# A change to a kernel

A Trainium2 kernel in raw Bass. Each change is traced through the code before it is run; then its result is given, and at the end why.

## The inputs

From the reference program:

~~~python
D_MODEL = 1024
BATCH = 1
SEQ = 1024
DEPTH = 1
DEC_BATCH = 8
DEC_SEQ = 1
PAST_LEN = 8192
PAGE_SIZE = 128
POOL_WIDTH = D_MODEL // 4
POOL_WINDOWS = (2, 4, 8, 16)
N_POOL_GROUPS = len(POOL_WINDOWS)
POOL_GROUP = POOL_WIDTH // N_POOL_GROUPS
POOL_BUF = max(POOL_WINDOWS) - 1
SCONV_WIDTH = (D_MODEL - POOL_WIDTH) // 2
CONF_WIDTH = D_MODEL - POOL_WIDTH - SCONV_WIDTH
HEAD_DIM = 64
SCONV_K = 3
CONF_K = 31
D_FF = 4 * D_MODEL
IN_SPLITS = tuple(np.cumsum([POOL_WIDTH, SCONV_WIDTH, SCONV_WIDTH, SCONV_WIDTH, CONF_WIDTH]).tolist())
IN_COLS = POOL_WIDTH + 3 * SCONV_WIDTH + 2 * CONF_WIDTH
N_MOD = 6
EPS = 1e-6
kernel_name = "hybrid_pool_shortconv_conformer_decoder_step"
_drawn_inputs = setup_inputs
def setup_inputs(seed: int = 0) -> dict:
    key = jax.random.key(seed)
    ks = jax.random.split(key, 24)
    f32 = jnp.float32
    nrm = lambda k, s, sc: (jax.random.normal(k, s, f32) * sc)
    D = D_MODEL
    return {
        "x_prompt": nrm(ks[0], (BATCH, SEQ, D), 1.0),
        "x_sample": nrm(ks[1], (DEC_BATCH, DEC_SEQ, D), 1.0),
        "c_prompt": nrm(ks[2], (BATCH, D), 1.0),
        "c_sample": nrm(ks[3], (DEC_BATCH, D), 1.0),
        "state_pool": nrm(ks[4], (DEPTH, DEC_BATCH, POOL_BUF, POOL_WIDTH), 1.0),
        "state_sconv": nrm(ks[5], (DEPTH, DEC_BATCH, SCONV_K - 1, SCONV_WIDTH), 1.0),
        "state_conf": nrm(ks[6], (DEPTH, DEC_BATCH, CONF_K - 1, CONF_WIDTH), 0.5),
        "w_ada": nrm(ks[7], (DEPTH, D, N_MOD * D), 0.5 * D ** -0.5),
        "b_ada": nrm(ks[8], (DEPTH, N_MOD * D), 0.01),
        "norm1_g": 1.0 + nrm(ks[9], (DEPTH, D), 0.02),
        "norm2_g": 1.0 + nrm(ks[10], (DEPTH, D), 0.02),
        "w_in": nrm(ks[11], (DEPTH, D, IN_COLS), D ** -0.5),
        "pool_w": nrm(ks[12], (DEPTH, N_POOL_GROUPS, POOL_GROUP, POOL_GROUP), POOL_GROUP ** -0.5),
        "pool_scale": 1.0 + nrm(ks[13], (DEPTH, POOL_WIDTH), 0.1),
        "sconv_w": nrm(ks[14], (DEPTH, SCONV_K, SCONV_WIDTH), SCONV_K ** -0.5),
        "conf_w": nrm(ks[15], (DEPTH, CONF_K, CONF_WIDTH), CONF_K ** -0.5),
        "conf_b": nrm(ks[16], (DEPTH, CONF_WIDTH), 0.01),
        "conf_ln_g": 1.0 + nrm(ks[17], (DEPTH, CONF_WIDTH), 0.02),
        "conf_ln_b": nrm(ks[18], (DEPTH, CONF_WIDTH), 0.01),
        "w_out": nrm(ks[19], (DEPTH, D, D), D ** -0.5),
        "w_ff1": nrm(ks[20], (DEPTH, D, D_FF), D ** -0.5),
        "w_ff2": nrm(ks[21], (DEPTH, D_FF, D), D_FF ** -0.5),
        "final_g": 1.0 + nrm(ks[22], (D,), 0.02),
    }
def setup_inputs(seed=0):
    import zlib
    import numpy as np
    out = dict(_drawn_inputs(seed))
    spreads = {}
    factors = {'b_ada': 3.001,
     'norm2_g': 6.242,
     'pool_scale': 3.806,
     'conf_b': 8.0,
     'conf_ln_g': 8.0,
     'conf_ln_b': 8.0,
     'final_g': 2.817}
    for name, (base, spread) in spreads.items():
        noise = np.random.default_rng([zlib.crc32(name.encode()), seed]).standard_normal(out[name].shape)
        drawn = base * np.exp(spread * noise) if base else spread * noise
        out[name] = __import__('jax').numpy.asarray(drawn.astype(out[name].dtype))
    for name, factor in factors.items():
        out[name] = (out[name] * factor).astype(out[name].dtype)
    return out
~~~

## The kernel

This version passes the check below. Parts that the changes do not touch are left out, as marked.

~~~python
from contextlib import ExitStack
import concourse.bass as bass
from concourse import mybir
F32 = mybir.dt.float32
F32R = mybir.dt.float32r
ALU = mybir.AluOpType
ACT = mybir.ActivationFunctionType
AX_X = mybir.AxisListType.X
P = 128
D = 1024
T = 1024
S = 8
N = T + S
NT = 3
TW = N // NT
KD = D // P
R = 1 + S
EPS = 1e-6
POOL_C, CONV_C = 2, 3
WINDOWS = (2, 4, 8, 16)
PBUF = 15
SK = 3
CK = 31
FF_C = 32
FG = 4
PAD = 16
MROUNDS = 3
MC = 6 * KD // MROUNDS
# ... lines 29 to 84 left out
HT = 262
CW = 2 * HT
QT = 258
# ... lines 88 to 94 left out
OPND = 2 * NP * CW
OPND_AT = (OPND, 2 * OPND, 3 * OPND, 0)
# ... lines 97 to 100 left out
FFW_AT = 4 * OPND
# ... lines 102 to 104 left out
RAW_AT = FFW_AT
# ... lines 106 to 109 left out
BANK_X, BANK_Y, BANK_V = (4, 2), 0, 6
# ... lines 111 to 113 left out
ROW_OF = (6, 7, 0, 1, 4, 5, 2, 3)
# ... lines 115 to 125 left out
PART_BANKS = [4, 5, 0, 2, 3, 6, 7, 4] + [(5, 0, 4)[i % 3] for i in range(3 * KD)]
# ... lines 127 to 172 left out
def decoder_trunk(nc, x_prompt, x_sample, c_prompt, c_sample, state_pool, state_sconv, state_conf,
# ... lines 174 to 177 left out
    def sb(name, shape, dt=F32, scope=ctx):
        return scope.enter_context(nc.sbuf_tensor(name, shape, dt))
    def sem(name):
        return ctx.enter_context(nc.semaphore(name))
    with ctx:
# ... lines 183 to 188 left out
        def span(at, n):
            i = (at >= bounds[1]) + (at >= bounds[2])
            return plain[i][:, at - bounds[i]:at - bounds[i] + n]
# ... lines 192 to 196 left out
        wraw = slots(span(SLOT_AT, 6 * 1024))[:, :, 0, :]
        whi = slots(rounded(SLOT_AT, 6 * 1024))[:, :, 1, :].rearrange("p s (k n) -> p s k n", n=P)
        wlo = slots(rounded(SLOT_AT, 6 * 1024))[:, :, 2, :].rearrange("p s (k n) -> p s k n", n=P)
        work = [span(WORK_AT, PAD + N), span(WORK_AT + PAD + N, PAD + N), span(6 * N, PAD + N)]
        wk = [w[:, PAD:] for w in work]
# ... lines 202 to 208 stand in the diff
        A2 = sb("A2", [P, KD, R])
        pw = misc[:, 0:256].rearrange("p (c n) -> p c n", c=POOL_C)
        last_cols = misc[:, 256:512].rearrange("p (a n) -> p a n", a=2)
        past_pool = misc[:, 512:528].rearrange("p (c n) -> p c n", c=POOL_C)
        past_sconv = misc[:, 528:552].rearrange("p (c n) -> p c n", c=CONV_C)
        past_conf = misc[:, 552:576].rearrange("p (c n) -> p c n", c=CONV_C)
# ... lines 215 to 217 left out
        xs = sb("xs", [P, KD, S])
        gate_s = sb("gate_s", [P, KD, S])
        hs = sb("hs", [P, KD, S])
        sample_sq = sb("sample_sq", [P, S])
        small = sb("small", [P, KD, S])
        sumsq = sb("sumsq", [P, R])
        rstd = sb("rstd", [P, R])
        b_adaT = vecT[:, 0:48]
        n1T, n2T = vecT[:, 48:56], vecT[:, 56:64]
# ... lines 227 to 239 stand in the diff
        st_sconv = span(rest + 10 * P, 3 * P)[0:S * (SK - 1)]
        def rows_of(ap):
# ... lines 242 to 244 left out
        glu = rows_of(span(0, CONV_C * N))
        dc = rows_of(span(CONV_C * N, CONV_C * N))
        yc_hi = rows_of(rounded(0, CONV_C * N))
# ... lines 248 to 279 left out
        y_rows = xT[:].rearrange("p k (q n) -> p k q n", n=QT)
# ... lines 281 to 301 left out
        def x_back(d):
            at = OPND_AT[2 + d % 4 // 2] + d % 2 * NP * CW
            return span(at, T)
# ... lines 305 to 311 stand in the diff
        acc = banks[:, 0:6, :].rearrange("p (a b) n -> p a b n", a=2)
        modps = banks[:, 6, :]
        tps = banks[:, 7, :]
# ... lines 315 to 317 left out
        vec_loaded = sem("vec_loaded")
# ... lines 319 to 332 left out
        tps_read = sem("tps_read")
# ... lines 334 to 338 left out
        xsq_ready = sem("xsq_ready")
        sq_used = sem("sq_used")
# ... lines 341 to 344 left out
        ms_ready = sem("ms_ready")
        root_ready = sem("root_ready")
# ... lines 347 to 370 left out
        x_updated = sem("x_updated")
# ... lines 372 to 410 left out
        part_read = sem("part_read")
# ... lines 412 to 414 left out
        rows_full = sem("rows_full")
        sumsq_ready = sem("sumsq_ready")
        out_ready = sem("out_ready")
        gain_loaded = sem("gain_loaded")
        y_stored = [sem(f"y_stored{i}") for i in range(2)]
# ... lines 420 to 425 stand in the diff
            if u < 2:
                engine.wait_ge(wlo_cut, u + 1)
# ... lines 428 to 437 left out
        def pair(ap):
            return ap.rearrange("p (t w) -> p t w", t=2)
# ... lines 440 to 457 left out
        def _(sp):
# ... lines 459 to 465 left out
            def load_ada(q):
# ... lines 467 to 469 left out
                if q < KD:
                    for m in range(2):
                        sp.dma_start(dst.rearrange("p (k m n) -> p k m n", k=KD, m=2)[:, :, m, :],
                                     w_ada[0, :, m * D + q * P:m * D + (q + 1) * P].rearrange("(k p) n -> p k n", p=P)
# ... lines 474 to 476 left out
                    sp.dma_start(dst, w_ada[0, k * P:(k + 1) * P, b * 2048:(b + 1) * 2048]
                                 ).then_inc(ada_loaded[q % ADA_SLOTS], 16)
# ... lines 479 to 488 stand in the diff
                          ).then_inc(vec_loaded, 16)
            load_ada(0)
# ... lines 491 to 498 left out
            for u in range(2, U_FF):
# ... lines 500 to 504 left out
                if UNITS[u][0] == ("p1", 4):
                    sp.wait_ge(states_ready, 1)
                    for j in range(POOL_C):
                        r, cols = 23 * j, slice(j * P, (j + 1) * P)
                        sp.dma_start(np_pool[0, 0, :, cols], states_out[r:r + PBUF, 0, :]).then_inc(new_stored, 16)
                        sp.dma_start(ns_pool[0, :, PBUF - 1, cols], states_out[r + PBUF:r + 23, 0, :]
                                     ).then_inc(new_stored, 16)
                    for j in range(CONV_C):
                        r, cols = 46 + 10 * j, slice(j * P, (j + 1) * P)
                        sp.dma_start(np_sconv[0, 0, :, cols], states_out[r:r + 2, 0, :]).then_inc(new_stored, 16)
# ... lines 515 to 517 left out
                        sp.dma_start(np_conf[0, 0, :, cols], states_out[r:r + CK - 1, 1, :]).then_inc(new_stored, 16)
# ... lines 519 to 622 left out
            for d in range(4, KD):
                return_x(d)
            sp.wait_ge(split_lo, lows_before(UP + 2 * GROUPS) + 2)
# ... lines 626 to 634 stand in the diff
        def _(pool):
            nc.gpsimd.memset(crow[:], 0.0).then_inc(crow_cleared, 1)
            made = 0
            def const(ins):
                nonlocal made
                made += 1
                ins.then_inc(const_ready, 1)
                return made
            const(nc.gpsimd.memset(ones[:], 1.0))
            pool.wait_ge(const_ready, const(nc.gpsimd.memset(ident[:], 0.0)))
            const(nc.gpsimd.affine_select(out=ident[:], in_=ident[:], compare_op=ALU.not_equal, fill=1.0,
                                          base=0, pattern=[[-1, P]], channel_multiplier=1))
# ... lines 647 to 652 stand in the diff
                half = slice(64 * (g % 2), 64 * (g % 2) + 64)
                pool.wait_ge(const_ready, const(nc.gpsimd.memset(head_rc[half, g // 2, :], 1.0 / w)))
                for t in range(w - 1):
                    const(nc.gpsimd.memset(head_rc[half, g // 2, t:t + 1], 1.0 / (t + 1)))
# ... lines 657 to 676 left out
            def link(ins):
                nonlocal links
                links += 1
                ins.then_inc(porder, 1)
                pool.wait_ge(porder, links)
# ... lines 682 to 721 left out
            def low_split(unit, g):
                pool.wait_ge(split_hi, high_at(unit, g))
                out, src, hi = split_of(g, 1), split_source(unit, g), split_of(g, 0).bitcast(F32)
                for b in range(0, HALF_N[g] // P, 4):
                    ins = nc.gpsimd.tensor_tensor(out[:, b:b + 4], src[:, b:b + 4], hi[:, b:b + 4], ALU.subtract)
                ins.then_inc(split_lo, 1)
# ... lines 728 to 732 left out
            for j in range(FG):
                pool.wait_ge(split_hi, 4 * last + j + 1)
                src = raw_of(last + j // 2).rearrange("p (f j) m n -> p f j (m n)", f=FG)[:, :, j % 2, :]
                out = late_split(j, 1).rearrange("p (f m) n -> p f (m n)", f=FG)
                hi = late_split(j, 0).bitcast(F32).rearrange("p (f m) n -> p f (m n)", f=FG)
# ... lines 738 to 743 stand in the diff
            act.dma_start(crow[0:1, :], c_prompt).then_inc(c_loaded, 16)
            act.dma_start(crow[1:R, :], c_sample).then_inc(c_loaded, 16)
            act.dma_start(xsrow[:], x_sample.rearrange("s a d -> (s a) d")).then_inc(xs_loaded, 16)
            def row_sum(i, rows, src):
                if i:
                    act.wait_ge(sumsq_ready, i)
                nc.scalar.activation(wk[1][rows, 0:D], src, ACT.Square, accum_out=sumsq[rows, i:i + 1]
# ... lines 751 to 760 left out
            def high(u, slot, n, nth, prev_chunk):
# ... lines 762 to 764 left out
                nc.scalar.activation(whi[:, slot, 0:n, :].rearrange("p k n -> p (k n)"),
                                     wraw[:, slot, 0:n * P], ACT.Copy).then_inc(whi_ready, 1)
                if 2 <= u < U_FF - 2:
                    nc.scalar.activation(wlo[:, slot, 0:n, :].rearrange("p k n -> p (k n)"),
                                         wraw[:, slot, 0:n * P], ACT.Copy, scale=-1.0).then_inc(wneg_ready, 1)
# ... lines 770 to 772 left out
            def root(n):
                act.wait_ge(ms_ready, n)
                nc.scalar.activation(rstd[:], rstd[:], ACT.Sqrt).then_inc(root_ready, 1)
# ... lines 776 to 782 left out
            def h_high(k):
                act.wait_ge(hpre_ready, k + 1)
                nc.scalar.activation(hhi[:, k, 0:T], wk[1 + k % 2][:, 0:T], ACT.Identity,
                                     bias=modT[:, k, 0:1]).then_inc(hhi_ready, 1)
            def cols_to_rows(k):
# ... lines 788 to 790 left out
                nc.scalar.activation(mod_part(k), modps[:, 0:2 * P], ACT.Copy).then_inc(mod_rows, 1)
            def cols_bias(k):
                act.wait_ge(tps_full, 2 + k)
                for m in range(2):
                    j = m * KD + k
                    nc.scalar.activation(modT[:, j, :], tps[:, 32 * m:32 * m + R], ACT.Identity,
                                         bias=b_adaT[:, j:j + 1]).then_inc(cols_biased, 1)
# ... lines 798 to 800 left out
            nc.scalar.activation(dc[:, :, 0:256], chunk_of(m)[:, :, 0:256], ACT.Copy).then_inc(st_copied, 1)
# ... lines 802 to 806 left out
            act.wait_ge(tps_read, 3)
# ... lines 808 to 819 left out
            def ya_high(c):
                n = CHUNK_AT[("ya", c)]
                act.wait_ge(psum_full, n + 1)
                nc.scalar.activation(tiled(yab_hi[:, c, :]), flat(chunk_of(n)), ACT.Copy,
                                     scale=pscaleT[:, c:c + 1]).then_inc(yhi_ready, 1)
            for u in range(UNIT_AT[("p2", 0)]):
# ... lines 826 to 833 left out
                if kind == "p1" and c == 5:
                    for j in range(CONV_C):
# ... lines 836 to 838 left out
                        nc.scalar.activation(wk[1 + j % 2][:], dc[:, j, :], ACT.Sigmoid,
                                             bias=lbT[:, j:j + 1]).then_inc(lsig_ready, 1)
# ... lines 841 to 848 left out
                if kind == "gg" and c == 2:
                    act.dma_start(ns_pool[0, :, 0:PBUF - 1, :], state_pool[0, :, 1:PBUF, :]).then_inc(old_stored, 16)
                    act.dma_start(ns_sconv[0, :, 0:SK - 2, :], state_sconv[0, :, 1:SK - 1, :]).then_inc(old_stored, 16)
                    act.dma_start(ns_conf[0, :, 0:CK - 2, :], state_conf[0, :, 1:CK - 1, :]).then_inc(old_stored, 16)
                if kind == "u":
                    act.wait_ge(psum_full, n + 1)
                    nc.scalar.activation(last_cols[:, 0, 23 * c:23 * c + 23],
                                         chunk_of(n)[:, 2, TW - 23:TW], ACT.Copy).then_inc(last_u, 1)
                    if c == 1:
                        act.wait_ge(pool_ready, 1)
                    nc.scalar.activation(tiled(wk[c]), ps, ACT.Copy).then_inc(u_ready, 1)
# ... lines 860 to 862 left out
                if kind == "v":
# ... lines 864 to 868 left out
                    nc.scalar.activation(tiled(wk[0]), ps, ACT.Copy).then_inc(v_ready, 1)
# ... lines 870 to 872 left out
                if kind == "gb":
                    act.wait_ge(yb_ready, c + 1)
                    nc.scalar.activation(yab_hi[:, POOL_C + c, :], wk[0][:], ACT.Copy).then_inc(yhi_ready, 1)
                if kind == "p1" and c == 5:
                    for j in range(CONV_C):
                        act.wait_ge(silu_ready, j + 1)
                        nc.scalar.activation(yc_hi[:, j, :], dc[:, j, :], ACT.Copy).then_inc(yhi_ready, 1)
            def oper_high(i, p):
                src = {0: (2 * i, 0), 1: (2 * i + 1, 0), 6: (2 * i + 1, 1)}.get(p)
                if src is None:
# ... lines 883 to 886 left out
                    src, scale = mix_tile(i, p), 1.0
                else:
                    d, half = src
                    act.wait_ge(freed_v, FREED_V[CHUNK_AT[("p2", d)]])
                    src, scale = xT[:, d, half * 512:half * 512 + 512], A2[:, d, 0:1]
# ... lines 892 to 898 left out
            def ext_high_of(n):
# ... lines 900 to 905 left out
                nc.scalar.activation(out, src, ACT.Copy).then_inc(ext_high, 1)
# ... lines 907 to 912 left out
            def high_split(unit, g):
# ... lines 914 to 930 left out
                nc.scalar.activation(split_of(g, 0), src, ACT.Copy).then_inc(split_hi, 1)
                if unit == 0 and g == 3:
                    nc.scalar.activation(split_of(g, 1), src, ACT.Copy, scale=-1.0).then_inc(first_lo_neg, 1)
            raw0 = raw_of(0).rearrange("p (i h) m n -> p i h m n", h=2)
            def first_copy(nth):
# ... lines 936 to 939 left out
                elif nth == 2:
                    nc.scalar.activation(mixed[:, 1], raw0[:, :, 1, 1, :], ACT.Copy).then_inc(first_neg, 1)
                else:
                    act.wait_ge(first_sum[1], 16)
                    low_made(act, U_FF - 1)
                    nc.scalar.activation(mixed[:, 2], mixed[:, 1], ACT.Copy, scale=-1.0).then_inc(first_neg, 1)
# ... lines 946 to 998 left out
            def activate(unit, n):
# ... lines 1000 to 1004 left out
                nc.scalar.activation(tile[:, :, 0:QT], tile[:, :, 0:QT], ACT.Square).then_inc(hid_ready, 1)
            def queue_high(n):
                act.wait_ge(stage_loaded[stage_of(n)], stage_loads(n))
                act.wait_ge(product_made, queue_free(n))
                nc.scalar.activation(queue_piece(n, 0), stage(n), ACT.Copy).then_inc(queue_hi, 1)
# ... lines 1010 to 1036 left out
            nc.scalar.activation(rb[:, :, 1, 258:HT], banks[:, BANK_X[0], 0:S].rearrange("p (h s) -> p h s", h=2),
                                 ACT.Copy).then_inc(rb_ready, 1)
            nc.scalar.activation(rb[:, 1, :, 0:256], banks[:, BANK_X[0] + 1, :].rearrange("p (t n) -> p t n", t=2),
                                 ACT.Copy).then_inc(rb_ready, 1)
            act.wait_ge(spread_full, 2 * (NT - 1) + 2)
            nc.scalar.activation(rb[:, 0, :, 0:256], banks[:, BANK_X[0], :].rearrange("p (t n) -> p t n", t=2),
                                 ACT.Copy).then_inc(rb_ready, 1)
# ... lines 1044 to 1091 left out
            for g in range(GROUPS):
# ... lines 1093 to 1113 left out
                    high_split(unit + 2, 2)
                    high_split(unit + 2, 3)
                else:
# ... lines 1117 to 1125 stand in the diff
                    if d >= 3:
                        act.wait_ge(tail_summed, q * (KD - 2) + d - 2)
                    elif q >= 2:
                        act.wait_ge(sq_used, 1 + q)
                    nc.scalar.activation(tail_square(q, 0 if d == 0 else 1 + d % 2), y(d)[:, q, 0:256], ACT.Square
                                         ).then_inc(tail_squared, 1)
# ... lines 1132 to 1137 stand in the diff
        def _(dve):
            links = 0
            def link(ins):
                nonlocal links
                links += 1
                ins.then_inc(order, 1)
                dve.wait_ge(order, links)
# ... lines 1145 to 1156 left out
            def mean_squares(n, src, width):
                for rows, cols in ((slice(0, P), slice(0, KD)), (slice(0, S), slice(KD, R))):
                    ins = nc.vector.tensor_scalar(rstd[rows, cols], src[rows, cols], 1.0 / width, EPS,
# ... lines 1160 to 1162 left out
                    else:
                        ins.then_inc(ms_ready, 1)
            def diagonals(n, dst):
                dve.wait_ge(root_ready, n)
                link(nc.vector.reciprocal(rstd[:], rstd[:]))
                link(nc.vector.tensor_scalar(dst[:, T:N], ident[:, 0:S], rstd[:, KD:R], None, ALU.mult))
                for i0, i1 in ((0, 3), (3, 6), (6, KD)):
                    nc.vector.tensor_tensor(dst[:, i0 * P:i1 * P].rearrange("p (i n) -> p i n", n=P),
                                            ident[:].unsqueeze(1).broadcast_to([P, i1 - i0, P]),
                                            rstd[:, i0:i1].unsqueeze(2).broadcast_to([P, i1 - i0, P]), ALU.mult
                                            ).then_inc(diag_ready, 1)
            dve.wait_ge(sumsq_ready, R)
# ... lines 1175 to 1182 stand in the diff
            dve.wait_ge(psum_full, m + 1)
            dve.wait_ge(st_copied, 2)
            nc.vector.tensor_copy(xT[:, :, T:N], chunk_of(m)[:, 2, 376:376 + KD * S]
# ... lines 1186 to 1189 left out
            def mod_finish(b):
# ... lines 1191 to 1193 left out
                bias = b_adaT[:, b * MC:(b + 1) * MC].rearrange("p (j q) -> p j q", q=4)
                for j in range(4):
                    ins = nc.vector.tensor_tensor(dst[:, j], src[:, j],
                                                  bias[:, j].unsqueeze(2).broadcast_to([P, 4, R]), ALU.add)
                    if j < 3:
                        ins.then_inc(order, 1)
                ins.then_inc(mod_ready, 1)
# ... lines 1201 to 1240 left out
            for g, w in enumerate(WINDOWS):
                half, c = slice(64 * (g % 2), 64 * (g % 2) + 64), g // 2
                rows = st[half, c, 256:256 + S * PBUF].rearrange("p (b t) -> p b t", b=S)
                ins = nc.vector.tensor_reduce(past_pool[half, c, :], rows[:, :, PBUF - (w - 1):PBUF], AX_X, ALU.add)
# ... lines 1245 to 1247 left out
            def convolve(count):
                nonlocal done
                for c, s in steps[done:done + count]:
                    if s == 0:
                        dve.wait_ge(glu_ready, c + 1)
                        tap = 3 * (CK - 1) + c
                        ins = nc.vector.tensor_scalar(dc[:, c, :], glu[:, c, :], tapT[:, tap:tap + 1],
                                                      cbT[:, c:c + 1], ALU.mult, ALU.add)
                    else:
                        dve.wait_ge(conv_step, done)
                        if s < CK:
                            tap = 3 * (CK - 1 - s) + c
                            ins = nc.vector.scalar_tensor_tensor(dc[:, c, s:T], glu[:, c, 0:T - s],
                                                                 tapT[:, tap:tap + 1], dc[:, c, s:T],
                                                                 ALU.mult, ALU.add)
                        else:
                            ins = nc.vector.tensor_tensor(dc[:, c, T:N], dc[:, c, T:N], past_conf[:, c, :], ALU.add)
                    ins.then_inc(conv_step, 1)
                    done += 1
            def pooled(c):
# ... lines 1268 to 1286 left out
                for hf, s in ((0, low), (1, high_)):
# ... lines 1288 to 1291 left out
                    ins = nc.vector.scalar_tensor_tensor(u[p, 2 * PAD:], s[p, 2 * PAD:], 1.0 / w, u[p, 2 * PAD:],
# ... lines 1293 to 1295 left out
                    else:
                        ins.then_inc(pool_ready, 1)
# ... lines 1298 to 1303 left out
            def residual(n, d, gate):
# ... lines 1305 to 1311 left out
                nc.vector.tensor_copy(gate_s[:, d, :], ps[:, 2, w2:TW]).then_inc(freed_v, 1)
# ... lines 1313 to 1315 left out
            def residual_sample(out, wait_copy, updated):
                dve.wait_ge(freed_v, wait_copy)
                nc.vector.tensor_tensor(small[:], gate_s[:], modT[:, 2 * KD:3 * KD, 1:R], ALU.mult
                                        ).then_inc(x_updated, 1)
                dve.wait_ge(x_updated, updated - 1)
                nc.vector.tensor_tensor(out, xT[:, :, T:N], small[:], ALU.add).then_inc(x_updated, 1)
            for u in range(UNIT_AT[("p2", 0)]):
# ... lines 1323 to 1383 left out
                if kind == "p1":
# ... lines 1385 to 1390 left out
                    if c == LN_ROOT:
                        dve.wait_ge(sq_used, 1)
# ... lines 1393 to 1434 left out
            def mix(i, p):
                d, half, scale, prior = {2: (2 * i + 1, 1, 2 * i + 1, 4), 3: (2 * i, 0, 2 * i, 2),
# ... lines 1437 to 1446 left out
            def oper_low(i, p):
# ... lines 1448 to 1451 left out
                if src is None:
                    ins = nc.vector.tensor_tensor(out, two(mix_tile(i, p)), hi, ALU.subtract)
                else:
                    d, half = src
                    ins = nc.vector.scalar_tensor_tensor(out, two(xT[:, d, half * 512:half * 512 + 512]),
# ... lines 1457 to 1588 left out
            def add_c(unit, c, bank, p, nth):
# ... lines 1590 to 1592 left out
                nc.vector.tensor_tensor(tile, tile, banks[:, bank:bank + 2, 0:HT], ALU.add).then_inc(c_added, 1)
# ... lines 1594 to 1653 left out
            dve.wait_ge(sq_used, 2)
# ... lines 1655 to 1657 left out
            nc.vector.tensor_scalar(rstd[0:S, KD:R], banks[0:S, BANK_X[0], KD:R], 1.0 / D, EPS, ALU.mult, ALU.add
                                    ).then_inc(ms_ready, 1)
# ... lines 1660 to 1710 left out
            def gather(w, n):
# ... lines 1712 to 1716 left out
                bank = (BANK_X[jj], BANK_Y, BANK_X[jj], BANK_V, BANK_X[jj], BANK_V, BANK_X[jj])[p]
# ... lines 1718 to 1760 left out
            def part(q, d):
# ... lines 1762 to 1766 left out
                nc.vector.scalar_tensor_tensor(out, ps[:, 0:256], modT[:, 5 * KD + d, 0:1], out, ALU.mult, ALU.add
                                               ).then_inc(part_added, 1)
                nc.vector.tensor_copy(gate_s[:, d, 2 * q:2 * q + 2], ps[:, 256:QT]).then_inc(part_read, 1)
            def add_part(q, d):
                dve.wait_ge(tail_squared, q * KD + d + 1)
                if d > 1:
# ... lines 1773 to 1799 stand in the diff
                    if q == 0 and d in (1, 2, 3):
                        rejoin(4 + d)
# ... lines 1802 to 1809 stand in the diff
                        dve.wait_ge(gain_loaded, 16)
# ... lines 1811 to 1834 stand in the diff
                if n < 0:
                    return
# ... lines 1837 to 1841 left out
                elif name == "lnmean":
                    pe.wait_ge(centred, CONV_C)
                elif name == "lnvar":
                    pe.wait_ge(ln_scaled, CONV_C)
# ... lines 1846 to 1886 left out
            def token_sums(out, rows, first, last):
                for i in range(KD):
                    ins = nc.tensor.matmul(out[:, i:i + 1], rows[:, i * P:(i + 1) * P], ones[:, 0:1],
                                           start=(first and i == 0), stop=last, skip_group_check=True)
                return ins
            def sample_sums(out, rows, stop):
                return nc.tensor.matmul(out[0:S, KD:R], rows, ones[:, 0:1], start=False, stop=stop,
                                        skip_group_check=True)
            def spread(n, m, t):
# ... lines 1896 to 1898 left out
                nc.tensor.matmul(chunk_of(m)[:, t, 0:TW], ones[:], wk[1][:, t * TW:(t + 1) * TW],
                                 start=True, stop=True).then_inc(psum_full if t == NT - 1 else spread_full, 1)
            pe.wait_ge(const_ready, 3)
            for i in range(KD):
                n = CHUNK_AT[("x", i)]
                pe.wait_ge(x_loaded[i], 16)
                freed(n - 2)
                for k in range(KD):
# ... lines 1907 to 1915 stand in the diff
                                           ident[0:32, 0:32])
            last.then_inc(tps_full, 1)
# ... lines 1918 to 1922 left out
            for c in range(CONV_C):
                cols = slice(c * P, (c + 1) * P)
# ... lines 1925 to 1983 left out
            for u in range(U_FF):
# ... lines 1985 to 1994 left out
                if u == 0:
                    pe.wait_ge(quarters_ready, 1)
                    pe.wait_ge(tps_read, 3)
# ... lines 1998 to 2036 left out
                if kind == "gb" and c == 2:
                    pe.wait_ge(mod_ready, 2)
                    pe.wait_ge(last_u, 2)
                    pe.wait_ge(last_v, 2 * CONV_C)
# ... lines 2041 to 2051 left out
                if kind == "p1" and c == LN_ROOT - 1:
                    pe.wait_ge(states_ready, 1)
                    for j in (0, 2):
                        pe.wait_ge(sq_added, 1) if j == 0 else pe.wait_ge(sq_ready, CONV_C)
                        token_sums(tps, wk[j], j == 0, j == 2)
                        last = sample_sums(tps, wk[j][:, T:N], j == 2)
                    last.then_inc(sq_used, 1)
# ... lines 2059 to 2090 left out
            token_sums(banks[:, x1 + 1, :], xT[:, 1, :], False, True).then_inc(two_summed, 1)
# ... lines 2092 to 2111 left out
            def hidden_sums():
# ... lines 2113 to 2115 left out
                pe.wait_ge(xsq_ready, 1)
                sample_sums(banks[:, x0, :], sample_sq[:], True).then_inc(sq_used, 1)
            def hidden_spread(tail):
                if tail:
                    pe.wait_ge(ms_ready, 3)
# ... lines 2121 to 2160 left out
            def down(w, n):
# ... lines 2162 to 2167 left out
                bank = (BANK_X[jj], BANK_Y, BANK_X[jj], BANK_V, BANK_X[jj], BANK_V, BANK_X[jj])[p]
# ... lines 2169 to 2192 left out
            def part(q, d):
                i, half, t = q * KD + d, q // 2, q % 2
                j, dd = divmod(d, 2)
                bank, before = PART_BANKS[i], part_before(i)
                if before >= 0:
                    pe.wait_ge(part_read, before + 1)
# ... lines 2199 to 2205 left out
                for b in range(FG):
                    for w, x in ((0, 0), (0, 1), (1, 0)):
                        src = halves(piece(2 + half, x, 3 + b))[:, t, 0:QT]
                        last = nc.tensor.matmul(banks[:, bank, 0:QT], late_split(j, w)[:, 2 * b + dd, :], src,
# ... lines 2210 to 2216 stand in the diff
                    nc.tensor.matmul(out[:, 2 * q + c:2 * q + c + 1], tail_square(q, 0)[:, c * P:(c + 1) * P],
                                     ones[:, 0:1], start=(c == 0), stop=False, skip_group_check=True)
                pe.wait_ge(tail_squared, (q + 1) * KD)
# ... lines 2220 to 2228 stand in the diff
                if i == 0:
                    pe.wait_ge(y_added, NP * GROUPS * PAIRS)
                if i >= 2:
                    pe.wait_ge(out_ready, i - 1)
                else:
                    pe.wait_ge(part_read, KD)
                bank = 2 if i % 2 == 0 else 6
                for k in range(KD):
                    last = nc.tensor.transpose(banks[:, bank + k // 4, (k % 4) * P:(k % 4 + 1) * P],
                                               y(k)[:, i // 2, i % 2 * P:(i % 2 + 1) * P], ident[:])
                last.then_inc(rows_full, 1)
            for q in range(4):
                for d in range(KD):
                    part(q, d)
                    if q and d == 1:
                        quarter_sums(q - 1)
                    if q and d == 3:
# ... lines 2246 to 2254 stand in the diff
                last = nc.tensor.transpose(banks[0:S, 4 + k // 4, (k % 4) * P:(k % 4 + 1) * P], hs[:, k, :], ident[:])
            last.then_inc(rows_full, 1)
_INS = ["x_prompt", "x_sample", "c_prompt", "c_sample", "state_pool", "state_sconv", "state_conf", "w_ada", "b_ada",
        "norm1_g", "norm2_g", "w_in", "pool_w", "pool_scale", "sconv_w", "conf_w", "conf_b", "conf_ln_g",
        "conf_ln_b", "w_out", "w_ff1", "w_ff2", "final_g"]
_OUTS = [(1, T, D), (S, 1, D), (1, 1, PBUF, 256), (1, 1, SK - 1, 384), (1, 1, CK - 1, 384),
         (1, S, PBUF, 256), (1, S, SK - 1, 384), (1, S, CK - 1, 384)]
# ... lines 2262 to 2272 left out
    for i, shape in enumerate(_OUTS):
# ... lines 2274 to 2277 left out
~~~

## The check

Each version is built for the chip and then run in the instruction-level simulator with its race detector on. The run must end, and the outputs must be finite and agree with the reference within bounds. A version can fail by a data race, a semaphore race, a deadlock, NaN or inf, wrong values, a read of memory that it has not written, or a refusal by the build. The simulator fills memory that was never written with NaN and refuses most reads of bytes that still belong to an earlier tile. The race detector takes semaphore waits and drains, with what follows from them, as order. Queue order serves between TensorE's matmuls and transposes, except in the row-tile case below; on another engine it does not order a compute instruction's write after an earlier compute instruction's read, whatever the distance. It also counts as data races, when nothing orders them, two engines on one PSUM bank and 32-partition quadrant, reads included; two matmuls from different row tiles of one tiling mode into one bank and quadrant; and two Pool instructions in which different Q7 cores both read or both write the same 16 partitions, the cores being counted from each operand's start partition. A wait on an engine's compute instruction covers its earlier compute instructions. Most reads of SBUF or PSUM bytes last written under another tensor's name are refused, padding included.

## Change 1, to the kernel above

~~~diff
--- before.py
+++ after.py
@@ -202,7 +202,8 @@
         ident = sb("ident", [P, P])
         ones = sb("ones", [P, P])
         modT = sb("modT", [P, 6 * KD, R])
-        vecT = sb("vecT", [P, 84])
+        vecT = sb("vecT", [P, 92])
+        eps = sb("eps", [P, 1])
         tapT = span(7 * N + PAD, CK * CONV_C)
         cT = span(CT_AT, 2 * P).rearrange("p (k r) -> p k r", k=KD)
         A1 = span(A1_AT, KD * R).rearrange("p (k r) -> p k r", k=KD)
@@ -227,13 +228,14 @@
         pscaleT = vecT[:, 64:66]
         sconvT = vecT[:, 66:75]
         cbT, lgT, lbT = vecT[:, 75:78], vecT[:, 78:81], vecT[:, 81:84]
+        finalT = vecT[:, 84:92]
         xrow = span(H_AT, KD * D).rearrange("p (i n) -> p i n", n=D)
         rest = H_AT + KD * D
         xsrow = span(rest, D)[0:S]
         crow = span(rest + D, D)[0:32]
         csig = span(rest + 2 * D, D)[0:32]
         rest += 3 * D
-        vrow = span(rest, P)[0:84]
+        vrow = span(rest, P)[0:92]
         taprow = span(rest + P, P)[0:CK * CONV_C]
         st_pool = span(rest + 2 * P, 2 * P)[0:S * PBUF]
         st_conf = span(rest + 4 * P, 6 * P)[0:S // 2 * (CK - 1)].rearrange("p (i n) -> p i n", i=2)
@@ -305,7 +307,10 @@
         def tail_square(q, k):
             return span(OPND_AT[q % 2] + k * CW, 256)
         gain = span(RAW_AT, D)
-        out_rows = [span(RAW_AT + 2048, D), span(RAW_AT + 3072, D)]
+        out_rows = [span(RAW_AT + 2048, D), span(RAW_AT + 3072, D), span(RAW_AT + 1024, D)]
+        sample_row = span(OPND_AT[0] + 3 * CW, D)[0:S]
+        def out_row(i):
+            return out_rows[2 if i == KD - 1 else i % 2]
         x_home = nc.dram_tensor("x_home", [KD, P, T], F32).ap()
         hid_home = nc.dram_tensor("hid_home", [UP, NP, P, CW], F32).ap()
         banks = ctx.enter_context(nc.psum_tensor("banks", [P, 8, 512], F32))
@@ -420,6 +425,8 @@
         old_stored = sem("old_stored")
         new_stored = sem("new_stored")
         states_ready = sem("states_ready")
+        sample_inverted = sem("sample_inverted")
+        sample_out = sem("sample_out")
         order = sem("order")
         porder = sem("porder")
         def low_made(engine, u):
@@ -479,10 +486,10 @@
             for i in range(KD):
                 sp.dma_start(xrow[:, i, :], x_prompt[0, i * P:(i + 1) * P, :]).then_inc(x_loaded[i], 16)
             rows = [(b_ada, 48), (norm1_g, 8), (norm2_g, 8), (pool_scale, 2), (sconv_w, 9),
-                    (conf_b, 3), (conf_ln_g, 3), (conf_ln_b, 3)]
+                    (conf_b, 3), (conf_ln_g, 3), (conf_ln_b, 3), (final_g, 8)]
             at = 0
             for v, n in rows:
-                v2 = (v.rearrange("l a n -> (l a n)") if len(v.shape) == 3 else v.rearrange("l n -> (l n)"))
+                v2 = v.rearrange({3: "l a n -> (l a n)", 2: "l n -> (l n)", 1: "n -> n"}[len(v.shape)])
                 sp.dma_start(vrow[at:at + n, :], v2.rearrange("(c p) -> c p", p=P)).then_inc(vec_loaded, 16)
                 at += n
             sp.dma_start(taprow[:], conf_w.rearrange("l a n -> (l a n)").rearrange("(c p) -> c p", p=P)
@@ -626,9 +633,9 @@
             sp.dma_start(gain, final_g.rearrange("(a n) -> a n", a=1).broadcast_to([P, D])).then_inc(gain_loaded, 16)
             for i in range(KD):
                 sp.wait_ge(out_ready, i + 1)
-                sp.dma_start(y_prompt[0, i * P:(i + 1) * P, :], out_rows[i % 2]).then_inc(y_stored[i % 2], 16)
-            sp.wait_ge(out_ready, KD + 1)
-            sp.dma_start(y_sample.rearrange("s a d -> (s a) d"), out_rows[0][0:S, :]).then_inc(y_stored[0], 16)
+                sp.dma_start(y_prompt[0, i * P:(i + 1) * P, :], out_row(i)).then_inc(y_stored[i % 2], 16)
+            sp.wait_ge(sample_out, 1)
+            sp.dma_start(y_sample.rearrange("s a d -> (s a) d"), sample_row).then_inc(y_stored[0], 16)
             sp.wait_ge(y_stored[0], 16 * 5)
             sp.wait_ge(y_stored[1], 16 * 4)
         @block.gpsimd
@@ -647,6 +654,7 @@
             const(nc.gpsimd.memset(pw[:], 0.0))
             const(nc.gpsimd.memset(last_cols[:], 0.0))
             const(nc.gpsimd.memset(sumsq[:], 1.0))
+            const(nc.gpsimd.memset(eps[:], EPS))
             for w in work:
                 const(nc.gpsimd.memset(w[:, 0:PAD], 0.0))
             for g, w in enumerate(WINDOWS):
@@ -738,6 +746,22 @@
                 for f in (0, 2):
                     ins = nc.gpsimd.tensor_tensor(out[:, f:f + 2], src[:, f:f + 2], hi[:, f:f + 2], ALU.subtract)
                 ins.then_inc(split_lo, 1)
+            pool.wait_ge(part_read, 4 * KD)
+            four = "p k (q s) -> p k q s"
+            gate_parts, sums = gate_s[:].rearrange(four, q=4), small[:].rearrange(four, q=4)
+            for d in range(0, KD, 2):
+                row = ROW_OF[d]
+                ins = nc.gpsimd.tensor_tensor(sums[:, d:d + 2], gate_parts[:, d:d + 2],
+                                              y_rows[:, row:row + 2, :, 256:QT], ALU.add)
+            link(ins)
+            link(nc.gpsimd.tensor_tensor(small[:], small[:], modT[:, 5 * KD:6 * KD, 1:R], ALU.mult))
+            link(nc.gpsimd.tensor_tensor(hs[:], small[:], xs[:], ALU.add))
+            link(nc.gpsimd.tensor_tensor(small[:], hs[:], hs[:], ALU.mult))
+            link(nc.gpsimd.tensor_tensor(small[:, 0:4], small[:, 0:4], small[:, 4:8], ALU.add))
+            link(nc.gpsimd.tensor_tensor(small[:, 0:2], small[:, 0:2], small[:, 2:4], ALU.add))
+            nc.gpsimd.tensor_tensor(sample_sq[:], small[:, 0, :], small[:, 1, :], ALU.add).then_inc(xsq_ready, 1)
+            nc.gpsimd.tensor_tensor(hs[:], hs[:], finalT.unsqueeze(2).broadcast_to([P, KD, S]), ALU.mult
+                                    ).then_inc(x_updated, 1)
         @block.scalar
         def _(act):
             act.wait_ge(crow_cleared, 1)
@@ -1117,9 +1141,9 @@
                     for j in range(FG):
                         late_high(j)
             def root_of(q):
-                act.wait_ge(ms_ready, 4 + q)
-                cols = slice(2 * q, 2 * q + (2 if q < 3 else 3))
-                nc.scalar.activation(rstd[:, cols], rstd[:, cols], ACT.Sqrt).then_inc(root_ready, 1)
+                act.wait_ge(sq_used, 3 + q)
+                nc.scalar.activation(rstd[:, 2 * q:2 * q + 2], banks[:, 1, 2 * q:2 * q + 2], ACT.Sqrt,
+                                     bias=eps[:], scale=1.0 / D).then_inc(root_ready, 1)
             for q in range(4):
                 for d in range(KD):
                     act.wait_ge(part_added, q * KD + d + 1)
@@ -1132,6 +1156,13 @@
                     if q and d == 3:
                         root_of(q - 1)
             root_of(3)
+            act.wait_ge(sq_used, 7)
+            nc.scalar.activation(rstd[0:S, KD:R], banks[0:S, 0, 0:1], ACT.Sqrt, bias=eps[0:S], scale=1.0 / D
+                                 ).then_inc(root_ready, 1)
+            act.wait_ge(sample_inverted, 1)
+            act.wait_ge(rows_full, KD + 1)
+            nc.scalar.activation(pair(sample_row), banks[0:S, 4:6, :], ACT.Copy, scale=rstd[0:S, KD:R]
+                                 ).then_inc(sample_out, 1)
             act.wait_ge(old_stored, 16 * 3)
             act.wait_ge(new_stored, 16 * (2 * POOL_C + 4 * CONV_C))
         @block.vector
@@ -1175,8 +1206,8 @@
             nc.vector.tensor_scalar(rstd[:], sumsq[:], 1.0 / D, EPS, ALU.mult, ALU.add).then_inc(ms_ready, 1)
             dve.wait_ge(tps_full, 1)
             nc.vector.tensor_copy(cT[:], tps[:, 192:448].rearrange("p (k r) -> p k r", k=KD)).then_inc(tps_read, 1)
-            nc.vector.tensor_copy(vecT[:], tps[:, 0:84]).then_inc(tps_read, 1)
-            nc.vector.tensor_copy(tapT[:], tps[:, 84:84 + CK * CONV_C]).then_inc(tps_read, 1)
+            nc.vector.tensor_copy(vecT[:], tps[:, 0:92]).then_inc(tps_read, 1)
+            nc.vector.tensor_copy(tapT[:], tps[:, 92:92 + CK * CONV_C]).then_inc(tps_read, 1)
             dve.wait_ge(tps_read, 3)
             diagonals(1, wk[1])
             m = CHUNK_AT["states"]
@@ -1773,27 +1804,17 @@
                     dve.wait_ge(tail_summed, q * (KD - 2) + d - 1)
                 nc.vector.tensor_tensor(tail_square(q, 0), tail_square(q, 0), tail_square(q, 1 + d % 2), ALU.add
                                         ).then_inc(tail_summed, 1)
-            def mean_of(q):
-                dve.wait_ge(sq_used, 3 + q)
-                ins = nc.vector.tensor_scalar(rstd[:, 2 * q:2 * q + 2], banks[:, 1, 2 * q:2 * q + 2], 1.0 / D, EPS,
-                                              ALU.mult, ALU.add)
-                if q == 3:
-                    link(ins)
-                    ins = nc.vector.tensor_scalar(rstd[0:S, KD:R], banks[0:S, 1, KD:R], 1.0 / D, EPS, ALU.mult, ALU.add)
-                ins.then_inc(ms_ready, 1)
             def invert(q):
                 dve.wait_ge(root_ready, 4 + q)
-                cols = slice(2 * q, 2 * q + (2 if q < 3 else 3))
+                cols = slice(2 * q, 2 * q + 2)
                 link(nc.vector.reciprocal(rstd[:, cols], rstd[:, cols]))
-            def rows_bank(i):
-                return banks[:, 4:6, :] if i == KD else banks[:, 2:4, :] if i % 2 == 0 else banks[:, 6:8, :]
             def rows_out(i):
                 dve.wait_ge(rows_full, i + 1)
-                if i >= 2:
+                if 2 <= i < KD - 1:
                     dve.wait_ge(y_stored[i % 2], 16 * (i // 2))
-                rows = slice(0, P if i < KD else S)
-                nc.vector.scalar_tensor_tensor(pair(out_rows[i % 2][rows]), rows_bank(i)[rows], rstd[rows, i:i + 1],
-                                               pair(gain[rows]), ALU.mult, ALU.mult).then_inc(out_ready, 1)
+                bank = 2 if i % 2 == 0 else 6
+                nc.vector.scalar_tensor_tensor(pair(out_row(i)), banks[:, bank:bank + 2, :], rstd[:, i:i + 1],
+                                               pair(gain), ALU.mult, ALU.mult).then_inc(out_ready, 1)
             rejoin(4)
             for q in range(4):
                 for d in range(KD):
@@ -1802,8 +1823,6 @@
                     if d >= 2:
                         add_part(q, d - 1)
                     part(q, d)
-                    if q and d == 2:
-                        mean_of(q - 1)
                     if q and d == 4:
                         invert(q - 1)
                     if q == 1 and d == 4:
@@ -1811,24 +1830,11 @@
                         dve.wait_ge(split_lo, lows_before(UP + 2 * GROUPS) + 4)
                     if q and d in (5, 7):
                         rows_out(2 * (q - 1) + d // 2 - 2)
-            dve.wait_ge(part_read, 4 * KD)
-            four = "p k (q s) -> p k q s"
-            gate_parts, sums = gate_s[:].rearrange(four, q=4), small[:].rearrange(four, q=4)
-            for d in range(0, KD, 2):
-                row = ROW_OF[d]
-                link(nc.vector.tensor_tensor(sums[:, d:d + 2], gate_parts[:, d:d + 2],
-                                             y_rows[:, row:row + 2, :, 256:QT], ALU.add))
-            link(nc.vector.tensor_tensor(small[:], small[:], modT[:, 5 * KD:6 * KD, 1:R], ALU.mult))
-            nc.vector.tensor_tensor(hs[:], small[:], xs[:], ALU.add).then_inc(x_updated, 1)
-            dve.wait_ge(x_updated, 5)
-            link(nc.vector.tensor_tensor(small[:], hs[:], hs[:], ALU.mult))
-            nc.vector.tensor_reduce(sample_sq[:], small[:].rearrange("p k s -> p s k"), AX_X, ALU.add
-                                    ).then_inc(xsq_ready, 1)
-            mean_of(3)
             invert(3)
             rows_out(KD - 2)
+            dve.wait_ge(root_ready, 8)
+            nc.vector.reciprocal(rstd[0:S, KD:R], rstd[0:S, KD:R]).then_inc(sample_inverted, 1)
             rows_out(KD - 1)
-            rows_out(KD)
         @block.tensor
         def _(pe):
             def freed(n):
@@ -1907,9 +1913,9 @@
                     last = nc.tensor.transpose(chunk_of(n)[:, k // 4, (k % 4) * P:(k % 4 + 1) * P],
                                                xrow[:, i, k * P:(k + 1) * P], ident[:])
                 last.then_inc(psum_full, 1)
-            pe.wait_ge(vec_loaded, 16 * 9)
-            nc.tensor.transpose(tps[:, 0:84], vrow[:], ident[0:84, 0:84])
-            nc.tensor.transpose(tps[:, 84:84 + CK * CONV_C], taprow[:], ident[0:CK * CONV_C, 0:CK * CONV_C])
+            pe.wait_ge(vec_loaded, 16 * 10)
+            nc.tensor.transpose(tps[:, 0:92], vrow[:], ident[0:92, 0:92])
+            nc.tensor.transpose(tps[:, 92:92 + CK * CONV_C], taprow[:], ident[0:CK * CONV_C, 0:CK * CONV_C])
             pe.wait_ge(c_ready, 1)
             for k in range(KD):
                 last = nc.tensor.transpose(tps[:, 192 + 32 * k:224 + 32 * k], csig[:, k * P:(k + 1) * P],
@@ -2210,7 +2216,7 @@
                                                 start=(b == 0 and w == 0 and x == 0), stop=(b == FG - 1 and w == 1))
                 last.then_inc(part_full, 1)
             def quarter_sums(q):
-                pe.wait_ge(ms_ready, 3 + q)
+                pe.wait_ge(root_ready, 3 + q)
                 pe.wait_ge(tail_summed, (q + 1) * (KD - 2))
                 out = banks[:, 1, :]
                 for c in range(2):
@@ -2220,9 +2226,6 @@
                 for c in range(2):
                     last = nc.tensor.matmul(out[:, 2 * q + c:2 * q + c + 1], tail_square(q, 2)[:, c * P:(c + 1) * P],
                                             ones[:, 0:1], start=False, stop=True, skip_group_check=True)
-                if q == 3:
-                    pe.wait_ge(xsq_ready, 2)
-                    last = sample_sums(out, sample_sq[:], True)
                 last.then_inc(sq_used, 1)
             def rows_out(i):
                 pe.wait_ge(part_added, (i // 2 + 1) * KD)
@@ -2246,9 +2249,12 @@
                         rows_out(2 * q - 2)
                     if q and d == 5:
                         rows_out(2 * q - 1)
+            quarter_sums(3)
             rows_out(KD - 2)
             rows_out(KD - 1)
-            quarter_sums(3)
+            pe.wait_ge(part_read, 4 * KD)
+            pe.wait_ge(xsq_ready, 2)
+            nc.tensor.matmul(banks[0:S, 0, 0:1], sample_sq[:], ones[:, 0:1], start=True, stop=True).then_inc(sq_used, 1)
             pe.wait_ge(x_updated, 5)
             pe.wait_ge(part_read, 4 * KD)
             for k in range(KD):
~~~

### Trace

1. The diff in order:
 - `vecT` grows 84→92 columns; new `eps` [P,1].
 - `finalT = vecT[:, 84:92]`; `vrow` has 92 rows.
 - A third `out_rows` at RAW_AT+1024; `sample_row` at OPND_AT[0]+3*CW; `out_row(i)`.
 - Semaphores `sample_inverted` and `sample_out`.
 - SP also loads `final_g` into `vrow`, and stores through `out_row(i)` and `sample_row`.
 - Pool: `eps` memset, and the sample tail (`small`, `hs`, `sample_sq`, `xsq_ready`, `x_updated`).
 - ACT: `root_of` reads PSUM bank 1 itself; new sample root from bank 0 and scaled copy from banks 4-5.
 - DVE: `tps` copies shifted; `mean_of` and the sample tail removed; sample reciprocal added.
 - PE: `vec_loaded` 160, transposes of width 92, `quarter_sums` waits on `root_ready`, order at the end changed, sample matmul into bank 0.

2. Vector load. Do rows and counts agree? 48+8+8+2+9+3+3+3 = 84, plus 8 = 92. There are nine vectors and `taprow`, so 10 DMAs and 160, which PE awaits. `final_g` is 1-D, so the pattern is `"n -> n"`, then `(c p)` gives [8,128]. In `tps`, columns 0:92 and 92:185 stay below 192, where the condition rows start. Both DVE copies moved to the same columns. `finalT` is therefore written in full.

3. `eps` is Pool's seventh const: ones 1, ident 2 and 3, pw 4, last_cols 5, sumsq 6, eps 7. Later const numbers rise by one. The printed waits are PE's 3 and the ones that use the returned count; neither breaks. Does ACT's late read of `eps` follow the memset? Pool later increments `split_lo`; DVE waits `lows_before(...) + 4` in quarter 1. For q=0, however, `root_of(0)` runs around q=1, d=3. SP and DVE already depended on Pool splits, and PE multiplies the low parts before the parts exist; PE's lines for those waits are left out. Any such wait covers the memset, and the data flow requires one. No gap shows.

4. Quarter roots. `sq_used` is 1 for the layer norm and 2 for the hidden sums, so `quarter_sums(0..3)` give 3..6. `root_of(q)` waits 3+q: right. `root_ready` is 3 after the roots of the three `mean_squares` passes, then 4..7. `quarter_sums(1)` waits 4, so ACT has finished reading bank 1 before PE writes it again; `quarter_sums(3)` waits 6. PART_BANKS holds no 1, so no part matmul touches that bank. The first `start` of each quarter clears bits of finished sums only, and the columns of one quarter overwrite, then add. `root_of` writes `rstd` columns 2q, 2q+1. Are earlier DVE reads of `rstd` over? PE's `tail_summed` wait precedes `sq_used` 3, and it covers all earlier DVE work.

5. Numerics: Sqrt(sum·(1/D)+eps) is the affine that the Trainium skill gives for ACTIVATE (ScalarE: Activation LUTs), with a per-partition bias. The reciprocal stays on DVE. The same value as before results, and `eps[0:S]` matches eight partitions.

6. Pool tail. `pool.wait_ge(part_read, 4 * KD)` covers DVE's 32 `gate_s` copies and all earlier DVE writes to `small`, `xs` and the `y_rows` sample columns. All operands are SBUF, start at partition 0 and share Q7 cores.
 - The loop's four adds write disjoint pairs of `small`; ROW_OF pairs are (6,7), (0,1), (4,5), (2,3), so slices of two are valid, shape [P,2,4,2] on every side. The link on the last covers the others.
 - Each later step links before the next reads. The halving 8→4→2→1 sums all eight channel blocks: 0:4 + 4:8, 0:2 + 2:4, then 0 + 1.
 - The final `hs *= finalT` follows the linked read of `hs`; the unlinked `sample_sq` add before it touches only `small` and `sample_sq`. No hazard.
 `sample_sq` was last read by PE for `sq_used` 2, which DVE awaited, and Pool follows DVE.

7. Can two engines' increments of `x_updated` mix? The two `residual_sample` calls give 4, all DVE and all before `part_read` 32; Pool's is the fifth, and PE waits 5. `xsq_ready` 1 was awaited by PE before `sq_used` 2; Pool's is 2. Each wait has one way to be met.

8. Sample matmul. Bank 0 serves parts, but PE waits `part_read` 32, so DVE has read it. ACT reads `banks[0:S, 0, 0:1]` after `sq_used` 7; PE then writes only banks 4 and 5. Those too come after all parts were read. ACT reads them after `rows_full` 9, with `rstd[0:S, 8]` inverted under `sample_inverted`. DVE in turn waits `root_ready` 8 before inverting it. The pair view is [8,2,512] on both sides.

9. A cycle at the end? PE runs `quarter_sums(3)` on `tail_squared` 32, `tail_summed` 24, `root_ready` 6; all precede DVE's `invert(3)`. PE `rows_out(6)` needs `out_ready` 5 and `rows_out(7)` needs 6; DVE's in-loop calls give rows 0..5, hence 6. So PE reaches the sample matmul while DVE does row 6 and waits `root_ready` 8. Pool needs only `part_read`. ACT's `root_of(3)` needs `sq_used` 6. No cycle.

10. Output buffers. Row 7 goes to RAW_AT+1024..2048, beside `gain` (0..1024) and below `out_rows[0]` (2048). Are raw weights still there? The two late raw pieces are read in pairs of j, [4,2,2,128] = 2048 words each; SP's `+ 2` frees the first for `gain`, and DVE's `+ 4` in quarter 1 frees both. Row 7 is used once, so it needs no store wait. Row 6 waits `y_stored[0]` 48: stores 0, 2, 4. Final counts are 5 and 4, as SP waits.

11. `sample_row` length. With NP = 7 (the line for NP is left out), OPND = 7336 and the row spans 7336+1572 = 8908 to 9932, inside slot 0, whose end is 14672. Question: does it overwrite `tail_square(3, 0)` at 14672..14928? It does not overlap, and ACT writes after `sq_used` 7, after PE's `quarter_sums(3)` reads. The part matmuls' operands are also finished by `part_read` 32. As for crossing a tensor bound, `bounds = (0, OPND, FFW_AT, ARENA)` makes 7336..29344 one tensor, which includes it. ACT fills all [8,1024] under the plain name before SP reads after `sample_out`. Closed by those lines.

12. The tensor growth is 36 bytes a partition. The riskiest new access is `sample_row`, which stays inside its operand slot and is written after `act.wait_ge(sq_used, 7)`. The remaining doubt lies in the left-out waits on `const_ready` and the span bounds. No fault found; the forecast is a pass.

Verdict before the run: it passes the check (chance of passing: 84 in 100).

### Result

The version passed the check. It also gave the right result on a Trainium2 chip.

## Why change 1 passed

A near version failed with a data race:

~~~text
PsumBankConflict: PSUM bank conflict (core 0): PE WRITE(banks) and the earlier Activation READ(banks) both use PSUM bank 1, partitions 0-31, and nothing orders them: the earlier instruction is Activation instruction #627 and engine PE is only synchronized with Activation instructions through #626.
Prior Instruction I-2882 : ACT Activation wait:S[sq_used]>=6 out=[dt.float32@rstd_set+6:[[9, 128], [1, 2]]] in=[dt.float32@banks_set+518:[[4096, 128], [1, 2]], dt.float32@eps_set:[[1, 128], [1, 1]], 0.0009765625, 0] func=ActivationFunctionType.Sqrt  update:S[root_ready]++1
[cut]
~~~

From that version to this one:

~~~diff
--- before.py
+++ after.py
@@ -1158,5 +1158,5 @@
             root_of(3)
             act.wait_ge(sq_used, 7)
-            nc.scalar.activation(rstd[0:S, KD:R], banks[0:S, 1, KD:R], ACT.Sqrt, bias=eps[0:S], scale=1.0 / D
+            nc.scalar.activation(rstd[0:S, KD:R], banks[0:S, 0, 0:1], ACT.Sqrt, bias=eps[0:S], scale=1.0 / D
                                  ).then_inc(root_ready, 1)
             act.wait_ge(sample_inverted, 1)
@@ -2253,6 +2253,7 @@
             rows_out(KD - 2)
             rows_out(KD - 1)
+            pe.wait_ge(part_read, 4 * KD)
             pe.wait_ge(xsq_ready, 2)
-            sample_sums(banks[:, 1, :], sample_sq[:], True).then_inc(sq_used, 1)
+            nc.tensor.matmul(banks[0:S, 0, 0:1], sample_sq[:], ones[:, 0:1], start=True, stop=True).then_inc(sq_used, 1)
             pe.wait_ge(x_updated, 5)
             pe.wait_ge(part_read, 4 * KD)
~~~

The sample sum could most easily have broken on its PSUM bank. `root_of` now makes ACT read `banks[:, 1, 2 * q:2 * q + 2]` itself, so any later PE write to bank 1 must come after that read. `quarter_sums` has such a wait, `pe.wait_ge(root_ready, 3 + q)`, but nothing awaits `root_of(3)` before the sample matmul.

The near version put the sample sum into bank 1. Its message names that pair: the PE write and ACT's I-2882, which waits for `sq_used` 6 and reads columns 6 and 7 of bank 1. Disjoint columns do not help. The rule, in the message and in the Trainium skill's PSUM page, counts bank and quadrant.

Here the matmul writes `banks[0:S, 0, 0:1]`. Bank 0 was last used by the part with i = 30 (q 3, d 6), read by DVE. `pe.wait_ge(part_read, 4 * KD)` orders that read first; the earlier `part_added` wait of 32 in `rows_out` and `xsq_ready` 2, through Pool's own `part_read` wait, order it too. ACT reads bank 0 only after `sq_used` 7, and PE then writes only banks 4 and 5.

The trace in hindsight. The forecast was right. Step 8 decided it, with step 4: bank 0 is free by `part_read` 32, ACT's read waits for `sq_used` 7, and each reuse of bank 1 waits on `root_ready`. Step 4 misnames the sources of its count: the printed mean before the first root is a plain `tensor_scalar` of `sumsq`, not a `mean_squares` pass, and the mean before the third root, after `sq_used` 2, is not one either; the 3 holds.

Recounted: 92 rows and 160 for the loads, `root_ready` 4 to 8, `out_ready` 6 from the loop, stores 5 and 4, and 8908 to 9932 for `sample_row`.

Steps 3, 7, 10 and 11 rested partly on left-out lines: PE's `split_lo` waits, the number of `residual_sample` calls, the raw pieces, NP and the bounds. The pass settles those doubts for the simulator, and the chip gave the right result in its run. Step 12 ranked `sample_row` as riskiest; the near version broke at the sample matmul's bank.

To carry over. When a PSUM read moves to another engine, check every later TensorE write to that bank and quadrant, at other columns too, for a wait on the new reader, including the last write after the loop.
